# A change to a kernel

A Trainium2 kernel in raw Bass. Each change is traced through the code before it is run; then its result is given, and at the end why.

## The inputs

From the reference program:

~~~python
D_MODEL = 1024
BATCH = 1
SEQ = 1024
DEPTH = 2
GRID_W = 64
CTX_LEN = 256
ROPE_BASE = 10000.0
A_HEADS = 4
A_DQK = D_MODEL // (8 * A_HEADS)
A_DV = 2 * A_DQK
A_WIDTH = A_HEADS * A_DV
A_QK = A_HEADS * 2 * A_DQK
Q_BLOCK = 128
B_HEADS = 4
B_DK = D_MODEL // (4 * B_HEADS)
B_DV = D_MODEL // (4 * B_HEADS)
B_WIDTH = B_HEADS * B_DV
B_QK = B_HEADS * B_DK
RET_CHUNK = 128
RET_LOG_GAMMA = tuple(math.log(1.0 - 2.0 ** (-5 - h)) for h in range(B_HEADS))
C_GROUPS = 4
C_WIDTH = D_MODEL // 4
C_GW = C_WIDTH // C_GROUPS
POOL_WINDOWS = (2, 4, 8, 16)
D_WIDTH = D_MODEL // 4
CONV_K = 31
MIX_WIDTH = A_WIDTH + B_WIDTH + C_WIDTH + D_WIDTH
D_FF = ((8 * D_MODEL + 3 * 256 - 1) // (3 * 256)) * 256
COL_SIZES = (A_QK, A_WIDTH, B_QK, B_WIDTH, A_QK, B_QK, B_WIDTH, B_WIDTH, C_WIDTH, 2 * D_WIDTH)
CTX_COLS = A_QK + A_WIDTH + B_QK + B_WIDTH
IN_COLS = sum(COL_SIZES)
kernel_name = 'hybrid_diffusion_parallel_groups'
_drawn_inputs = setup_inputs
def setup_inputs(seed: int = 0) -> dict:
    key = jax.random.key(seed)
    ks = jax.random.split(key, 28)
    L, D = DEPTH, D_MODEL
    def nrm(k, shape, s):
        return jax.random.normal(k, shape, jnp.float32) * s
    def gain(k, shape):
        return 1.0 + 0.1 * jax.random.normal(k, shape, jnp.float32)
    return {
        'x': nrm(ks[0], (BATCH, SEQ, D), 1.0),
        'c': nrm(ks[1], (BATCH, D), 1.0),
        'ctx': nrm(ks[2], (BATCH, CTX_LEN, D), 1.0),
        'c_ctx': nrm(ks[3], (D,), 1.0),
        'w_ada': nrm(ks[4], (L, D, 6 * D), 0.5 * D ** -0.5),
        'b_ada': nrm(ks[5], (L, 6 * D), 0.02),
        'g_pre_mix': gain(ks[6], (L, D)),
        'g_post_mix': gain(ks[7], (L, D)),
        'g_pre_ffn': gain(ks[8], (L, D)),
        'g_post_ffn': gain(ks[9], (L, D)),
        'w_in': nrm(ks[10], (L, D, IN_COLS), D ** -0.5),
        'w_out': nrm(ks[11], (L, MIX_WIDTH, D), MIX_WIDTH ** -0.5),
        'lam_q1': nrm(ks[12], (L, A_DQK), 0.1),
        'lam_k1': nrm(ks[13], (L, A_DQK), 0.1),
        'lam_q2': nrm(ks[14], (L, A_DQK), 0.1),
        'lam_k2': nrm(ks[15], (L, A_DQK), 0.1),
        'g_subln': gain(ks[16], (L, A_DV)),
        'w_pool': nrm(ks[17], (L, C_GROUPS, C_GW, C_GW), C_GW ** -0.5),
        's_pool': 0.5 + 0.1 * jax.random.normal(ks[18], (L, C_WIDTH), jnp.float32),
        'conv_w': nrm(ks[19], (L, CONV_K, 1, D_WIDTH), CONV_K ** -0.5),
        'conv_b': nrm(ks[20], (L, D_WIDTH), 0.02),
        'conv_ln_g': gain(ks[21], (L, D_WIDTH)),
        'conv_ln_b': nrm(ks[22], (L, D_WIDTH), 0.02),
        'w_conv_out': nrm(ks[23], (L, D_WIDTH, D_WIDTH), D_WIDTH ** -0.5),
        'w_ffn_gate': nrm(ks[24], (L, D, D_FF), D ** -0.5),
        'w_ffn_up': nrm(ks[25], (L, D, D_FF), D ** -0.5),
        'w_ffn_down': nrm(ks[26], (L, D_FF, D), D_FF ** -0.5),
    }
def setup_inputs(seed=0):
    import zlib
    import numpy as np
    out = dict(_drawn_inputs(seed))
    spreads = {}
    factors = {'lam_q1': 26.857,
     'lam_k1': 5.361,
     'lam_q2': 8.0,
     'lam_k2': 200.0,
     'conv_b': 8.0,
     'conv_ln_g': 2.724,
     'conv_ln_b': 35.899,
     'g_subln': 3.816,
     's_pool': 3.522}
    for name, (base, spread) in spreads.items():
        noise = np.random.default_rng([zlib.crc32(name.encode()), seed]).standard_normal(out[name].shape)
        drawn = base * np.exp(spread * noise) if base else spread * noise
        out[name] = jnp.asarray(drawn.astype(out[name].dtype))
    for name, factor in factors.items():
        out[name] = (out[name] * factor).astype(out[name].dtype)
    return out
~~~

## The kernel

This version passes the check below. Parts that the changes do not touch are left out, as marked.

~~~python
import math
from contextlib import ExitStack
import numpy as np
import concourse.bass as bass
from concourse import mybir
ALU = mybir.AluOpType
ACT = mybir.ActivationFunctionType
AX = mybir.AxisListType
F32 = mybir.dt.float32
F16 = mybir.dt.float16
P = 128
D = 1024
KD = D // P
LAYERS = 2
CTX, LAT = 256, 1024
TOK = CTX + LAT
NTILE = TOK // P
# ... lines 18 to 25 left out
PADW = HALF + CTX + HALF + LAT + HALF
SEG = ((HALF, 0, CTX), (2 * HALF + CTX, CTX, LAT))
WS, XS = 64.0, 16.0
UNS = 1.0 / (WS * XS)
H, U, G, Y = 0, 8, 16, 24
CD_UNITS, B_UNITS, A_UNITS = 6, 10, 6
# ... lines 32 to 43 left out
def spans(t0):
    return [(a, min(a + 512, TOK)) for a in range(t0, TOK, 512)]
class Chain:
    def __init__(self, eng, s):
        self.eng, self.s, self.base, self.k = eng, s, 0, 0
    def link(self, ins):
        ins.then_inc(self.s, 1)
        self.k += 1
        self.eng.wait_ge(self.s, self.base + self.k)
    def enter(self, r, per):
        self.outer = self.base + self.k
        self.base, self.k = self.outer + r * per, 0
    def leave(self, n, per):
        assert self.k == per, (self.k, per)
        self.base, self.k = self.outer + n * per, 0
def build(nc, a, out):
    with ExitStack() as ctx:
        def sb(name, shape, dt=F32):
            return ctx.enter_context(nc.sbuf_tensor(name, shape, dt))
        def sem(name):
            return ctx.enter_context(nc.semaphore(name))
        R = sb("R", [P, 32, TOK])
        X = sb("X", [P, 4 * PADW])
        stage = sb("stage", [P, 2, KD, P])
        whi = sb("whi", [P, 2, KD, P], F16)
        wlo = sb("wlo", [P, 2, KD, P], F16)
        ident = sb("ident", [P, P])
        ones = sb("ones", [P, P])
        perm = sb("perm", [P, P])
        SW = sb("SW", [P, 768])
        T = sb("T", [P, 1024])
        small = sb("small", [P, LAYERS, SM_W])
# ... lines 76 to 81 stand in the diff
        nhalf = tiny[:, 0:1]
        epsv = tiny[:, 1:3]
        smax = tiny[:, 4:8].rearrange("p (b c) -> p b c", b=2)
        nbias = tiny[:, 8:12].rearrange("p (b c) -> p b c", b=2)
        den = tiny[:, 12:16].rearrange("p (b c) -> p b c", b=2)
        beta = tiny[:, 24:26]
        st8 = sb("st8", [P, 4, 8])
        rl, rinv = st8[:, 3, 0:4], st8[:, 3, 4:8]
        PS = ctx.enter_context(nc.psum_tensor("PS", [P, 8, 512], F32))
        R16 = R[:, :, :].rearrange("p r t -> p (r t)").bitcast(F16).rearrange("p (r t) -> p r t", r=32)
        PSF = PS[:, :, :].rearrange("p b t -> p (b t)")
        def hl(row, part, c0, c1):
            return R16[:, row, part * TOK + c0:part * TOK + c1]
        def hlr(row, n, part, c0, w):
            return R16[:, row:row + n, bass.ds(part * TOK + c0, w)]
        def slot(s, t0=0):
            return PSF[:, 1536 * s:1536 * s + TOK - t0]
# ... lines 99 to 101 left out
        def vv(l, kind, norm, stream, d):
            return vec[:, l, kind, norm, stream, d:d + 1]
        def xrow(i):
            return X[:, i * PADW:i * PADW + TOK]
# ... lines 106 to 132 left out
        PER_LAYER = dict(
# ... lines 134 to 136 left out
            states_zero=1, tr_ps=NTILE, v_tok=NTILE, k_tok=NTILE, vw=NTILE, kv_ps=NTILE, state=NTILE - 1, kv_fwd=NTILE - 1,
            state_fwd=NTILE - 1,
            sc_ps=NTILE, masked=NTILE, y_ps=NTILE, y_mid=NTILE, y_sq=NTILE, y_var=NTILE, y_pow=NTILE, y_norm=NTILE,
            yt_ps=NTILE, yb_sum=NTILE, yb_hi=NTILE, yb_done=NTILE,
            a_tab=64, perm_ps=12, rot=12, rot_hi=12, rot_lo=12, stk_ps=48, stk_act=24, stk_dve=24,
# ... lines 142 to 148 stand in the diff
        ffn_ring_landed = [sem(f"ffn_ring_landed{j}") for j in range(2)]
        ring_landed = [sem(f"ring_landed{j}") for j in range(3)]
        for l in range(LAYERS):
            for run in (("c", "l") if l < LAYERS - 1 else ("l",)):
                for n in "scores nbias exps w wt_ps wt_hi wt_lo pv o_sum o_var o_pow o_norm ot_ps ot_hi ot_done".split():
                    S[f"{n}_{run}{l}"] = sem(f"{n}_{run}_{l}")
        X16 = X[:, :].bitcast(F16)
# ... lines 156 to 167 left out
        def unit0(l, stage, part=0):
# ... lines 169 to 187 left out
        def row_lat(l, after_mix=True):
            return CTX if l == LAYERS - 1 else 0
        block = ctx.enter_context(nc.Block())
        B_ORDER = [1, 0] + list(range(NTILE - 1, CT - 1, -1))
        def fwd_products(i):
            return sum(t < NTILE - 1 for t in B_ORDER[:i + 1])
        def first_tok(l):
# ... lines 195 to 200 stand in the diff
            runs = [("l", CT, NTILE - CT, NTILE)]
            return runs if first_tok(l) else [("c", 0, CT, CT)] + runs
        def key_groups(nk):
            return [(g, min(4, nk - g)) for g in range(0, nk, 4)]
        def turned(p, w):
            return PS[:, 6, 0:w] if p < 2 else PSF[:, 1536 + TOK:1536 + TOK + w]
# ... lines 207 to 222 left out
        def pairs(eng, n, body, start=0):
            for i in range(2 * start):
                body(i, i, 0)
            if n > 2 * start + 2:
                with eng.Fori(start, n // 2 - 1) as r:
                    for j in range(2):
                        body(2 * r + j, j, r)
            for j in range(2):
                body(n - 2 + j, j, n // 2 - 1)
        @block.sync
        def _(sp):
            sp.dma_start(small[:, :, :], a["small"]).then_inc(S["smalls"], 16)
            sp.dma_start(csil[:, :, :], a["c2"]).then_inc(S["smalls"], 16)
# ... lines 236 to 248 stand in the diff
                             a["w_ada"][bass.ds(i + ADA_F0, 1)].rearrange("a p k m -> p (a k) m")
                             ).then_inc(ffn_ring_landed[j], 16)
            def stream(u0, n, K, src, then=None):
                start = 0
                if u0 == 0:
                    for j in range(2):
                        sp.dma_start(stage[:, j, 0:K, :], src[j]).then_inc(w_landed[j], 16)
# ... lines 256 to 258 left out
                with sp.Fori(start, n // 2) as r:
                    for j in range(2):
                        sp.wait_ge(S["w_lo"], 2 * r + (u0 + j - 1))
# ... lines 262 to 265 left out
            for l in range(LAYERS):
# ... lines 267 to 269 left out
                else:
                    sp.wait_ge(S["h_rows"], 2 * KD * l)
                    sp.wait_ge(S["stk_ps"], at("stk_ps", l-1) + 4 * 2 * (len(spans(0)) + len(spans(first_tok(l - 1)))))
                for j in range(2):
                    sp.dma_start(R[:, Y + j, :], a["cnt"][j]).then_inc(S["cd_tab"], 16)
# ... lines 275 to 279 left out
                for j in range(2):
                    sp.dma_start(xrow(2 + j), a["ropeB"][j]).then_inc(S["b_tab"], 16)
                sp.wait_ge(S["tr_ps"], at("tr_ps", l) + NTILE)
                sp.dma_start(RB[:, 0:1024], a["dmask"]).then_inc(S["d_tab"], 16)
                sp.wait_ge(S["yb_done"], at("yb_done", l) + NTILE - first_tok(l) // P)
                for j in range(2):
                    sp.dma_start(xrow(2 + j), a["ropeA"][j]).then_inc(S["a_tab"], 16)
# ... lines 287 to 291 left out
                sp.wait_ge(S["vec_ready"], 2 * l + 1)
# ... lines 293 to 303 left out
                for q, nf in enumerate(FPARTS):
                    gu, down = a["w_gu"][l][2 * f0:2 * (f0 + nf)], a[f"w_down{q}"][l]
                    if l or q:
                        stream(unit0(l, "gu", q), 2 * nf, KD, gu)
# ... lines 308 to 314 stand in the diff
                            modulation(j, j)
                        stream(unit0(l, "gu", q) + 2, 2 * nf - 2, KD, gu[2:2 * nf], lambda r, j: modulation(2 * r + (2 + j), j))
                        stream(unit0(l, "down", q), KD, nf, down, lambda r, j: modulation(2 * r + (2 * nf + j), j))
                    f0 += nf
            for d in range(KD):
                sp.wait_ge(S["h_rows"], 2 * KD * LAYERS - KD + d + 1)
                sp.dma_start(out[d], R[:, H + d, CTX:TOK]).then_inc(S["out_done"], 16)
            sp.wait_ge(S["out_done"], 16 * KD)
# ... lines 323 to 355 stand in the diff
                NG, keys = len(groups), nk * P
                def scores(r, h, c):
                    n = 4 * r + h
                    if not (isinstance(r, int) and n == 0):
                        pe.wait_ge(s("exps"), 2 * n + (c - 1))
                    if c and NG == 3 and not (isinstance(r, int) and n < 2):
# ... lines 362 to 367 left out
                def turn(r, h, p):
# ... lines 369 to 372 left out
                    if p == 2:
                        pe.wait_ge(s("exps"), 2 * n + 4 if not (isinstance(r, int) and n == 4 * nt - 1) else 2 * n + 2)
# ... lines 375 to 447 left out
            for i in range(ADA_FIRST):
                pe.wait_ge(ada_landed[i % 8], 32)
                for k in range(KD):
                    last = mm(PSF[:, 3072 + 2 * i:3074 + 2 * i], R[:, G + i, k * P:(k + 1) * P],
                              csil[:, k, :], start=(k == 0), stop=(k == KD - 1))
                last.then_inc(S["ada_used"], 1)
            pe.wait_ge(S["consts"], 32)
            for l in range(LAYERS):
# ... lines 456 to 464 stand in the diff
                pe.wait_ge(S["pooled"], at("pooled", l) + 2)
                for j in range(2):
                    for c, (c0, c1) in enumerate(sp0):
# ... lines 468 to 470 left out
                        mm(PS[:, 6 + n % 2, 0:c1 - c0], wpool[:, j, :], R[:, Y + 2 + j, c0:c1],
# ... lines 472 to 474 left out
                pe.wait_ge(S["slot_free"], u0 + 16)
# ... lines 476 to 516 left out
                def products(i):
                    pe.wait_ge(S["vw"], at("vw", l) + i + 1)
                    pe.wait_ge(S["k_tok"], at("k_tok", l) + i + 1)
                    if i >= 2:
                        pe.wait_ge(S["state"], at("state", l) + i - 1)
                        pe.wait_ge(S["kv_fwd"], at("kv_fwd", l) + fwd_products(i - 2))
                    for dr, vw in enumerate((T[:, 512:1024], vw_fwd)):
                        for q in range(2):
                            if (i < NTILE - 1, B_ORDER[i] < NTILE - 1)[dr]:
                                last = mm(PS[:, KV_BANKS[dr][i % 2], q * P:(q + 1) * P],
                                          T[:, (i % 2) * 256 + q * P:(i % 2) * 256 + (q + 1) * P],
                                          vw[:, (i % 2) * 256 + q * P:(i % 2) * 256 + (q + 1) * P], start=True, stop=True)
                    last.then_inc(S["kv_ps"], 1)
# ... lines 530 to 583 left out
                for u in range(A_UNITS):
                    gemm_unit(u0 + 16 + u, u % 2, KD, U, 0 if u < 2 or u >= 4 else t0)
                    for m, (i, c0, c1) in enumerate(rotary(l)):
                        if i == u - 1:
                            pe.wait_ge(S["slot_free"], u0 + 16 + u)
# ... lines 589 to 593 left out
                for n, (m, i, j, c0, c1) in enumerate(stacks(l)):
                    w = c1 - c0
                    pe.wait_ge(S["rot_lo"], at("rot_lo", l) + m + 1)
                    if n == 2:
                        pe.wait_ge(S["slot_free"], u0 + NIN)
# ... lines 599 to 614 left out
                pe.wait_ge(S["vt_done"], at("vt_done", l) + NTILE)
                for run, t_first, nt, nk in attend_runs(l):
                    attend(l, run, t_first, nt, nk)
                    pe.wait_ge(S[f"ot_done_{run}{l}"], nt)
# ... lines 619 to 638 stand in the diff
            A = nc.scalar.activation
            own = Chain(act, S["act_own"])
            def hi_part(v, j, K):
                act.wait_ge(w_landed[j], 8 * v + (16 - 8 * j))
                if not (isinstance(v, int) and v < 2):
                    act.wait_ge(S["units"], v - 1)
                A(whi[:, j, 0:K, :], stage[:, j, 0:K, :], ACT.Copy, scale=WS).then_inc(S["w_hi"], 1)
            def units(u0, n, evac):
                def body(i, j, r):
                    nxt = u0 + i + 1
                    if isinstance(i, int):
                        if nxt < len(UK):
                            hi_part(nxt, 1 - j, UK[nxt])
                    else:
                        hi_part(nxt, 1 - j, UK[u0 + 1])
# ... lines 654 to 677 stand in the diff
                NG, keys = len(groups), nk * P
                def exps(r, h, c):
                    n = 4 * r + h
                    act.wait_ge(s("nbias"), 2 * n + (c + 1))
                    if not (isinstance(r, int) and n < 2):
                        act.wait_ge(s("w"), n - 1)
                    A((P1, P2)[c][h % 2][:, 0:keys], slot(c)[:, 0:keys], ACT.Exp, scale=SCORE,
                      bias=nbias[:, h % 2, c:c + 1], accum_out=den[:, h % 2, c:c + 1]).then_inc(s("exps"), 1)
                def wt_hi(r, h, p):
# ... lines 687 to 692 left out
                    A(WTb(h, p)[:, 0, 0:w], turned(p, w), ACT.Copy).then_inc(s("wt_hi"), 1)
                def out_hi(r):
                    act.wait_ge(s("ot_ps"), r + 1)
                    A(hlr(Y, 2, 0, (t_first + r) * P, P), PS[:, 6, 0:256].rearrange("p (j t) -> p j t", j=2),
                      ACT.Copy, scale=sm(l, "g_sub")).then_inc(s("ot_hi"), 1)
# ... lines 698 to 717 left out
            A(T[:, 768:784], csil[:, :, :].rearrange("p k s -> p (k s)"), ACT.Tanh, scale=0.5).then_inc(S["c_tanh"], 1)
            act.wait_ge(S["lam_dots"], 1)
            A(lamv[:, 4:8], lamv[:, 0:4], ACT.Exp).then_inc(S["lam_exp"], 1)
            act.wait_ge(S["h_in"], 16 * KD)
            for d in range(KD):
                if d >= 2:
# ... lines 724 to 737 stand in the diff
                        last = A(dst[:, p0:p0 + n], slot(j, t0)[:, c0 - t0:c0 - t0 + n], kind,
                                 scale=UNS if r == 0 else UNS * 0.5)
                    last.then_inc(S["slot_free"], 1)
                for r in range(CD_UNITS // 2):
                    for j in range(2):
                        u = u0 + 2 * r + j
                        hi_part(u + 1, 1 - j, KD)
                        act.wait_ge(S["units"], u + 1)
# ... lines 746 to 748 left out
                units(u0 + 6, 4, lambda i, j, r: A(R[:, bass.ds(G + i, 1), :], slot(j), ACT.Copy,
                                                   scale=UNS).then_inc(S["slot_free"], 1))
                units(u0 + 10, 2, lambda i, j, r: A(R[:, G + 4 + i, t0:], slot(j, t0), ACT.Copy,
                                                    scale=UNS).then_inc(S["slot_free"], 1))
                units(u0 + 12, 4, lambda i, j, r: A(R[:, bass.ds(G + 6 + i, 1), t0:], slot(j, t0), ACT.Tanh,
                                                    scale=UNS * 0.5).then_inc(S["gate_tanh"], 1))
                for j in range(2):
                    for c, (c0, c1) in enumerate(sp0):
                        n = j * len(sp0) + c
                        act.wait_ge(S["pool_ps"], at("pool_ps", l) + n + 1)
                        A(hl(Y + 4 + j, 0, c0, c1), PS[:, 6 + n % 2, 0:c1 - c0], ACT.Copy,
                          scale=sm(l, "s_pool", j)).then_inc(S["pool_hi"], 1)
                for j in range(2):
                    act.wait_ge(S["centered"], at("centered", l) + j + 1)
                    A(xrow(j)[:, t0:], R[:, Y + 6 + j, t0:], ACT.Square).then_inc(S["cd_sq"], 1)
                act.wait_ge(S["var_ps"], at("var_ps", l) + 1)
                A(xrow(2)[:, t0:], slot(1, t0), ACT.Sqrt, scale=1.0 / 256, bias=epsv[:, 1:2]).then_inc(S["ln_root"], 1)
                for j in range(2):
                    act.wait_ge(S["zed"], at("zed", l) + j + 1)
                    A(xrow(j)[:, t0:], R[:, Y + 6 + j, t0:], ACT.Tanh, scale=0.5).then_inc(S["zed_tanh"], 1)
                for e in range(2):
                    for c, (c0, c1) in enumerate(sp0):
                        n = e * len(sp0) + c
                        act.wait_ge(S["pw_ps"], at("pw_ps", l) + n + 1)
                        A(hl(Y + 6 + e, 0, c0, c1), PS[:, 6 + n % 2, 0:c1 - c0], ACT.Copy,
                          scale=XS * 0.5).then_inc(S["pw_hi"], 1)
# ... lines 775 to 794 left out
                def gated_hi(n):
                    t = n + tq
                    act.wait_ge(S["yb_sum"], at("yb_sum", l) + n + 1)
                    A(hlr(Y + 2, 2, 0, t * P, P), R[:, G + 6:G + 8, t * P:(t + 1) * P], ACT.Copy,
                      scale=XS * 0.5 * UNS).then_inc(S["yb_hi"], 1)
                for n in range(NTILE - tq):
# ... lines 801 to 805 left out
                    A(SW[:, 0:512], ysum[n % 2], ACT.Square).then_inc(S["y_sq"], 1)
                for n in (NTILE - tq - 2, NTILE - tq - 1):
                    gated_hi(n)
                for v in range(A_UNITS):
                    u = u0 + 16 + v
                    hi_part(u + 1, 1 - v % 2, KD)
                    act.wait_ge(S["units"], u + 1)
                    if v < 4:
                        tr = 0 if v < 2 else t0
                        A(arow(v)[:, tr:TOK], slot(v % 2, tr), ACT.Copy, scale=UNS * XS).then_inc(S["slot_free"], 1)
                    elif v == 5:
                        for j in range(2):
                            A(arow(4 + j), slot(j), ACT.Copy, scale=UNS * XS).then_inc(S["slot_free"], 1)
                    for m, (i, c0, c1) in enumerate(rotary(l)):
                        if i == v - 1:
                            act.wait_ge(S["rot"], at("rot", l) + m + 1)
                            A(arow16(i, 2 * c0, c0 + c1), T[:, 512:512 + c1 - c0], ACT.Copy).then_inc(S["rot_hi"], 1)
                for n, (m, i, j, c0, c1) in enumerate(stacks(l)):
                    if n % 2 == 0:
                        act.wait_ge(S["stk_ps"], at("stk_ps", l) + n + 1)
                        A((Kst, Qst)[i // 2][:, 4 * (i % 2) + j, c0:c1], PS[:, STACK_BANKS[n % 4], 0:c1 - c0],
                          ACT.Copy).then_inc(S["stk_act"], 1)
                for t in range(NTILE):
                    act.wait_ge(S["vt_ps"], at("vt_ps", l) + t + 1)
                    A(Vst[:, t, :, 0, :], PS[:, VALUE_BANKS[t % 4], 0:256].rearrange("p (h e) -> p h e", h=HA),
                      ACT.Copy).then_inc(S["vt_hi"], 1)
                for run, t_first, nt, nk in attend_runs(l):
                    attend(l, run, t_first, nt, nk)
                def out_evac(i, j, r):
                    act.wait_ge(S["sq_used"], i + (KD * (4 * l + 1) - 1))
# ... lines 836 to 846 stand in the diff
                        if j == 0:
                            act.wait_ge(S["slot_free"], i + (unit0(l, "gu", q) - 1))
                            A(xrow(1)[:, t0:], slot(0, t0), ACT.Tanh, scale=UNS * 0.5).then_inc(S["g_tanh"], 1)
                        else:
                            act.wait_ge(S["slot_free"], i + (unit0(l, "gu", q) + 1))
                            A(hlr(G + r, 1, 0, t0, TOK - t0) if isinstance(r, int) else
                              R16[:, bass.ds(G + r, 1), t0:TOK], xrow(3)[:, t0:], ACT.Copy).then_inc(S["ffn_hi"], 1)
                    def down_evac(i, j, r):
                        if q == 0:
                            A(R[:, bass.ds(Y + i, 1), t0:], slot(j, t0), ACT.Copy, scale=UNS).then_inc(S["slot_free"], 1)
                        elif q == len(FPARTS) - 1:
                            act.wait_ge(S["slot_free"], i + (unit0(l, "down", q) + 1))
                            act.wait_ge(S["sq_used"], i + (KD * (4 * l + 3) - 1))
                            A(xrow(2 + j)[:, t0:], R[:, bass.ds(Y + i, 1), t0:], ACT.Square).then_inc(S["sq_ready"], 1)
# ... lines 861 to 870 stand in the diff
            RED = nc.vector.tensor_reduce
            own = Chain(dve, S["dve_own"])
            def lo_part(v, j, K):
                dve.wait_ge(S["w_hi"], v + 1)
                STT(wlo[:, j, 0:K, :], stage[:, j, 0:K, :], WS, whi[:, j, 0:K, :],
                    ALU.mult, ALU.subtract).then_inc(S["w_lo"], 1)
            def units(u0, n, evac, wait=True):
                def body(i, j, r):
                    nxt = u0 + i + 1
                    if isinstance(i, int):
                        if nxt < len(UK):
                            lo_part(nxt, 1 - j, UK[nxt])
                    else:
                        lo_part(nxt, 1 - j, UK[u0 + 1])
# ... lines 885 to 917 stand in the diff
                    last.then_inc(S["h_rows"], 1)
            def attend(l, run, t_first, nt, nk):
                s = lambda n: S[f"{n}_{run}{l}"]
                groups = key_groups(nk)
                NG, keys = len(groups), nk * P
                def maxima(r, h, c):
# ... lines 924 to 928 left out
                    TS(nbias[:, h % 2, c:c + 1], smax[:, h % 2, c:c + 1], -SCORE, lamv[:, 12 + l:13 + l] if c == 0 else None,
                       ALU.mult, ALU.add if c == 0 else ALU.bypass).then_inc(s("nbias"), 1)
# ... lines 931 to 935 left out
                def combine(r, h):
# ... lines 937 to 944 left out
                    STT(Wt[h % 2][:, 0:keys], P2[h % 2][:, 0:keys], beta[:, 0:1], P1[h % 2][:, 0:keys],
                        ALU.mult, ALU.add).then_inc(s("w"), 1)
# ... lines 947 to 997 left out
            def modulation(group, first, n, col):
# ... lines 999 to 1003 left out
                for b in range(n // KD):
                    l, m = divmod(first // KD + b, 6)
                    norm, kind = divmod(m, 3)
# ... lines 1007 to 1016 left out
                last.then_inc(S["vec_ready"], 1)
# ... lines 1018 to 1020 left out
            RED(lamv[:, 0:4], T[:, 256:384].rearrange("p (m e) -> p m e", m=4), AX.X, ALU.add).then_inc(S["lam_dots"], 1)
# ... lines 1022 to 1024 left out
            TS(cs, cs, 0.5, None, ALU.mult).then_inc(S["csil"], 1)
# ... lines 1026 to 1029 left out
            own.link(TT(lamv[:, 8:10], e2[:, :, 0], e2[:, :, 1], ALU.subtract))
            own.link(TT(lamv[:, 14:16], s2[:, :, 0], s2[:, :, 1], ALU.max))
            for l in range(LAYERS):
                own.link(TS(lamv[:, 10 + l:11 + l], lamv[:, 8 + l:9 + l], -1.0, -LAM_INIT[l], ALU.mult, ALU.add))
                own.link(TS(sm(l, "g_sub"), sm(l, "g_sub"), XS * (1.0 - LAM_INIT[l]), None, ALU.mult))
# ... lines 1035 to 1040 stand in the diff
                t0 = first_tok(l)
                sp0 = spans(t0)
                u0 = unit0(l, "in")
                scale_rows(l, 0, 0)
                for i in range(CD_UNITS):
                    lo_part(u0 + i + 1, (i + 1) % 2, KD)
                dve.wait_ge(S["slot_free"], u0 + 6)
# ... lines 1048 to 1056 left out
                def tap(n):
                    for x, (j, (p0, c0, w)) in enumerate(lanes):
# ... lines 1059 to 1061 left out
                        if isinstance(n, int) and n == 0:
                            TS(acc, src, wv, sm(l, "conv_b", j), ALU.mult, ALU.add).then_inc(S["conv"], 1)
                        else:
                            dve.wait_ge(S["conv"], at("conv", l) + NL * n + (x + 1 - NL))
                            STT(acc, src, wv, acc, ALU.mult, ALU.add).then_inc(S["conv"], 1)
                tap(0)
                def b_step(first_tap, gate, row0):
                    def f(i, j, r):
                        for x in range(3):
                            tap(3 * i + (first_tap + x))
                        if gate:
                            dve.wait_ge(S["gate_tanh"], at("gate_tanh", l) + i + 1)
                            row = R[:, bass.ds(G + 6 + i, 1), t0:]
# ... lines 1075 to 1220 left out
                for v in range(A_UNITS):
                    lo_part(u0 + 16 + v + 1, (v + 1) % 2, KD)
                    for m, (i, c0, c1) in enumerate(rotary(l)):
                        if i != v - 1:
                            continue
                        w, row = c1 - c0, arow(i)
# ... lines 1227 to 1254 left out
                for q, nf in enumerate(FPARTS):
                    def ffn_evac(i, j, r):
# ... lines 1257 to 1259 left out
                        else:
                            dve.wait_ge(S["units"], i + (unit0(l, "gu", q) + 1))
                            dve.wait_ge(S["slot_free"], i + unit0(l, "gu", q))
                            STT(xrow(3)[:, t0:], xrow(2)[:, t0:], 2.0 ** -17, slot(1, t0), ALU.mult, ALU.mult).then_inc(S["slot_free"], 1)
                            dve.wait_ge(S["ffn_hi"], at("ffn_hi", l) + r + (done + 1))
                            TT(R16[:, bass.ds(G + r, 1), TOK + t0:2 * TOK], xrow(3)[:, t0:].rearrange("p (a t) -> p a t", a=1),
                               R16[:, bass.ds(G + r, 1), t0:TOK], ALU.subtract).then_inc(S["ffn_lo"], 1)
                    def down_evac(i, j, r):
                        if q:
                            dve.wait_ge(S["units"], i + (unit0(l, "down", q) + 1))
                            row = R[:, bass.ds(Y + i, 1), t0:]
                            STT(row, slot(j, t0).rearrange("p (a t) -> p a t", a=1), UNS, row,
                                ALU.mult, ALU.add).then_inc(S["slot_free"], 1)
# ... lines 1273 to 1275 left out
                if l == 0:
                    modulation(2, ADA_F0, ADA_FFN, 3072)
                    dve.wait_ge(S["vec_ready"], 3)
# ... lines 1279 to 1283 left out
        def _(pool):
            TT = nc.gpsimd.tensor_tensor
            own = Chain(pool, S["pool_own"])
            def add_squares(inst, t0):
                for d in range(KD):
                    q = KD * inst + d
# ... lines 1290 to 1308 stand in the diff
                gaps = [(0, HALF), (HALF + CTX, HALF), (PADW - HALF, HALF)] if not t0 else \
                    [(0, 2 * HALF + CTX), (PADW - HALF, HALF)]
                for g0, n in gaps:
# ... lines 1312 to 1316 left out
                for j in range(2):
                    pool.wait_ge(S["slot_free"], u0 + 1 + j)
# ... lines 1319 to 1337 left out
                for n in range(NTILE - t0 // P):
                    pool.wait_ge(S["y_var"], at("y_var", l) + n + 1)
                    TT(st8[:, 2, :], st8[:, 3, :], nhalf[:, 0:1].to_broadcast([P, 8]), ALU.pow).then_inc(S["y_pow"], 1)
                for run, t_first, nt, nk in attend_runs(l):
                    with pool.Fori(0, nt) as r:
# ... lines 1343 to 1350 stand in the diff
    row, col = (tok // 64).astype(f), (tok % 64).astype(f)
    def rope(d):
        nf = d // 4
        inv = (f(10000.0) ** (-np.arange(nf, dtype=f) / f(nf))).astype(f)
        ang = np.concatenate([row[:, None] * inv, col[:, None] * inv], axis=-1).astype(f)
# ... lines 1356 to 1374 left out
    rtab = np.zeros((P, 18))
# ... lines 1376 to 1386 left out
        for n, c0 in ((CTX, 0), (LAT, CTX)):
# ... lines 1388 to 1441 left out
~~~

## The check

Each version is built for the chip and then run in the instruction-level simulator with its race detector on. The run must end, and the outputs must be finite and agree with the reference within bounds. A version can fail by a data race, a semaphore race, a deadlock, NaN or inf, wrong values, a read of memory that it has not written, or a refusal by the build. The simulator fills memory that was never written with NaN and refuses most reads of bytes that still belong to an earlier tile.

## Change 1, to the kernel above

~~~diff
--- before.py
+++ after.py
@@ -76,6 +76,7 @@
         vec = sb("vec", [P, LAYERS, 3, 2, 2, KD])
         csil = sb("csil", [P, KD, 2])
         bada = sb("bada", [P, 48])
+        per_tok = sb("per_tok", [P, 2, NTILE])
         tiny = sb("tiny", [P, 44])
         lamv = tiny[:, 8:24]
         rtab = tiny[:, 26:44]
@@ -142,7 +143,7 @@
             vt_ps=NTILE, vt_hi=NTILE, vt_done=NTILE, g_tanh=NF, ffn_hi=NF, ffn_lo=NF)
         S = {n: sem(n) for n in
              ("consts smalls b_ada csil c_tanh lam_dots lam_exp ada_used vec_ready small_const w_hi w_lo units "
-              "slot_free act_own dve_own pool_own h_in out_done sq_ready sq_used sumsq root u_scaled u_hi u_done h_rows").split()}
+              "slot_free act_own dve_own pool_own h_in out_done sq_ready sq_used sumsq mean_sq root diag spread inv y_scaled u_scaled u_pool u_shifted u_hi u_done h_rows").split()}
         S |= {n: sem(n) for n in PER_LAYER}
         ada_landed = [sem(f"ada_landed{i}") for i in range(8)]
         w_landed = [sem(f"w_landed{j}") for j in range(2)]
@@ -195,6 +196,14 @@
             return CTX if l == LAYERS - 1 else 0
         def segs(l):
             return SEG[1:] if first_tok(l) else SEG
+        POOL_ROWS = (3, 6)
+        SUMMED = [0, 1, 3, 5, 7]
+        def by_vector(base, d):
+            return base // KD * (KD - len(POOL_ROWS)) + sum(x not in POOL_ROWS for x in range(d + 1))
+        def by_pool(base, d):
+            return base // KD * len(POOL_ROWS) + sum(x in POOL_ROWS for x in range(d + 1))
+        def wrow(d):
+            return xrow((2, 3, 0)[d % 3])
         def streams(t0):
             return [(0, CTX, TOK)] if t0 else [(1, 0, CTX), (0, CTX, TOK)]
         def attend_runs(l):
@@ -236,13 +245,13 @@
             sp.dma_start(T[:, 0:256], a["lam"]).then_inc(S["smalls"], 16)
             sp.dma_start(bada[:, 0:ADA_FIRST], a["b_ada"][:, 0:ADA_FIRST]).then_inc(S["b_ada"], 16)
             sp.dma_start(ones[:, :], a["ones"]).then_inc(S["smalls"], 16)
+            for name, dst in (("ident", ident), ("rtab", rtab)):
+                sp.dma_start(dst[:, :], a[name]).then_inc(S["consts"], 16)
             for d in range(KD):
                 sp.dma_start(R[:, H + d, :], a["x"][d]).then_inc(S["h_in"], 16)
             for i in range(ADA_FIRST):
                 sp.dma_start(R[:, G + i, 0:1024].rearrange("p (k m) -> p k m", k=KD), a["w_ada"][i]
                              ).then_inc(ada_landed[i % 8], 16)
-            for name, dst in (("ident", ident), ("rtab", rtab)):
-                sp.dma_start(dst[:, :], a[name]).then_inc(S["consts"], 16)
             def modulation(i, j):
                 sp.wait_ge(S["ada_used"], i + (ADA_F0 - 1))
                 sp.dma_start(ffn_ring[j].rearrange("p (k m) -> p k m", k=KD),
@@ -308,7 +317,7 @@
                         stream(unit0(l, "down", q), KD, nf, down)
                     else:
                         stream(unit0(l, "gu", q), 2, KD, gu[0:2])
-                        sp.wait_ge(S["sumsq"], 3)
+                        sp.wait_ge(S["u_done"], 2 * KD)
                         sp.wait_ge(S["vec_ready"], 2)
                         sp.dma_start(bada[:, 0:ADA_FFN], a["b_ada"][:, ADA_F0:ADA_F0 + ADA_FFN]).then_inc(S["b_ada"], 16)
                         for j in range(2):
@@ -323,33 +332,56 @@
         @block.tensor
         def _(pe):
             mm = nc.tensor.matmul
-            def gemm_unit(u, j, K, row0, t0):
+            def gemm_unit(u, j, K, row0, t0, rows_from=None):
                 pe.wait_ge(S["w_lo"], u + 1)
                 if not (isinstance(u, int) and u < 2):
                     pe.wait_ge(S["slot_free"], u - 1)
+                def products(k, c0, c1):
+                    for q, (w, part) in enumerate(((whi, 0), (whi, 1), (wlo, 0))):
+                        last = mm(slot(j, t0)[:, c0 - t0:c1 - t0], w[:, j, k, :], hl(row0 + k, part, c0, c1),
+                                  start=(k == 0 and q == 0), stop=(k == K - 1 and q == 2))
+                    return last
+                if rows_from is None:
+                    for c0, c1 in spans(t0):
+                        for k in range(K):
+                            last = products(k, c0, c1)
+                else:
+                    for k in range(K):
+                        pe.wait_ge(S["u_done"], rows_from + k + 1)
+                        for c0, c1 in spans(t0):
+                            last = products(k, c0, c1)
+                last.then_inc(S["units"], 1)
+            def gemm(u0, n, K, row0, t0, then=lambda i, j, r: None, rows_from=None):
+                def body(i, j, r):
+                    first = isinstance(i, int) and i == 0
+                    gemm_unit(i + u0, j, K, row0, t0, rows_from if first else None)
+                    then(i, j, r)
+                pairs(pe, n, body, start=int(u0 == 0 or rows_from is not None))
+            def per_token(row, t0, d):
+                for x in range((TOK - t0) // P):
+                    last = mm(PS[:, 7, x * KD + d:x * KD + d + 1], row[:, t0 + x * P:t0 + (x + 1) * P], ones[:, 0:1],
+                              start=True, stop=True)
+                return last
+            def spread(inst, t0):
+                pe.wait_ge(S["diag"], inst + 1)
                 for c0, c1 in spans(t0):
-                    o = slot(j, t0)[:, c0 - t0:c1 - t0]
-                    for k in range(K):
-                        for q, (w, part) in enumerate(((whi, 0), (whi, 1), (wlo, 0))):
-                            last = mm(o, w[:, j, k, :], hl(row0 + k, part, c0, c1),
-                                      start=(k == 0 and q == 0), stop=(k == K - 1 and q == 2))
-                last.then_inc(S["units"], 1)
-            def gemm(u0, n, K, row0, t0, then=lambda i, j, r: None):
-                def body(i, j, r):
-                    gemm_unit(i + u0, j, K, row0, t0)
-                    then(i, j, r)
-                pairs(pe, n, body, start=int(u0 == 0))
+                    last = mm(slot(0, t0)[:, c0 - t0:c1 - t0], ones[:, :], xrow(1)[:, c0:c1], start=True, stop=True)
+                last.then_inc(S["spread"], 1)
+            def sum_rows(inst, t0):
+                if inst in SUMMED:
+                    pe.wait_ge(S["sq_used"], KD * (inst + 1))
+                    per_token(xrow(0), t0, 0).then_inc(S["sumsq"], 1)
+                else:
+                    for d in range(KD):
+                        pe.wait_ge(S["sq_ready"], KD * inst + d + 1)
+                        per_token(xrow(2 + d % 2), t0, d).then_inc(S["sq_used"], 1)
+                spread(inst, t0)
             def ffn_modulation(i, j, turn):
                 pe.wait_ge(ffn_ring_landed[j], 16 * turn + 16)
                 for k in range(KD):
                     last = mm(PSF[:, bass.ds(2 * i + 3072, 2)], ffn_ring[j][:, k * P:(k + 1) * P], csil[:, k, :],
                               start=(k == 0), stop=(k == KD - 1))
                 last.then_inc(S["ada_used"], 1)
-            def sum_rows(inst, t0):
-                pe.wait_ge(S["sq_used"], KD * (inst + 1))
-                for c0, c1 in spans(t0):
-                    last = mm(slot(0, t0)[:, c0 - t0:c1 - t0], ones[:, :], xrow(0)[:, c0:c1], start=True, stop=True)
-                last.then_inc(S["sumsq"], 1)
             def attend(l, run, t_first, nt, nk):
                 s = lambda n: S[f"{n}_{run}{l}"]
                 groups = key_groups(nk)
@@ -456,9 +488,9 @@
                 t0 = first_tok(l)
                 sp0 = spans(t0)
                 u0 = unit0(l, "in")
+                pe.wait_ge(S["inv"], 4 * l + 1)
+                gemm(u0, CD_UNITS, KD, U, t0, rows_from=2 * KD * l)
                 pe.wait_ge(S["u_done"], 2 * KD * l + KD)
-                pe.wait_ge(S["root"], 4 * l + 1)
-                gemm(u0, CD_UNITS, KD, U, t0)
                 gemm(u0 + 6, 4, KD, U, 0)
                 gemm(u0 + 10, 6, KD, U, t0)
                 pe.wait_ge(S["cd_tab"], at("cd_tab", l) + 64)
@@ -619,20 +651,20 @@
                 gemm(unit0(l, "out"), KD, KD, Y, t0)
                 pe.wait_ge(S["slot_free"], unit0(l, "out") + KD)
                 sum_rows(4 * l + 1, t0)
-                pe.wait_ge(S["root"], 4 * l + 2)
+                pe.wait_ge(S["inv"], 4 * l + 2)
                 sum_rows(4 * l + 2, t0)
-                pe.wait_ge(S["u_done"], 2 * KD * (l + 1))
+                pe.wait_ge(S["inv"], 4 * l + 3)
                 for q, nf in enumerate(FPARTS):
                     with_ada = l == 0 and q == 0
                     gemm(unit0(l, "gu", q), 2 * nf, KD, U, t0,
-                         *([ffn_modulation] if with_ada else []))
+                         *([ffn_modulation] if with_ada else []), **({} if q else {"rows_from": 2 * KD * l + KD}))
                     pe.wait_ge(S["ffn_lo"], at("ffn_lo", l) + sum(FPARTS[:q + 1]))
                     gemm(unit0(l, "down", q), KD, nf, G, t0,
                          *([lambda i, j, r: ffn_modulation(i + 2 * nf, j, r + nf)] if with_ada else []))
                 pe.wait_ge(S["slot_free"], unit0(l + 1, "in"))
                 sum_rows(4 * l + 3, t0)
                 if l < LAYERS - 1:
-                    pe.wait_ge(S["root"], 4 * l + 4)
+                    pe.wait_ge(S["inv"], 4 * l + 4)
                     sum_rows(4 * l + 4, t0)
         @block.scalar
         def _(act):
@@ -654,24 +686,20 @@
                     act.wait_ge(S["units"], nxt)
                     evac(i, j, r)
                 pairs(act, n, body)
-            def root(inst, t0):
-                act.wait_ge(S["sumsq"], inst + 1)
-                A(xrow(1)[:, t0:], slot(0, t0), ACT.Sqrt, scale=1.0 / D, bias=epsv[:, 0:1]).then_inc(S["root"], 1)
+            def spread_out(inst, t0):
+                act.wait_ge(S["spread"], inst + 1)
+                A(xrow(1)[:, t0:], slot(0, t0), ACT.Copy).then_inc(S["inv"], 1)
             def squares_of_h(inst, t0, first_rows):
                 for d in range(KD):
                     q = KD * inst + d
                     act.wait_ge(S["h_rows"], first_rows + d + 1)
                     act.wait_ge(S["sq_used"], q - 1)
                     A(xrow(2 + d % 2)[:, t0:], R[:, H + d, t0:], ACT.Square).then_inc(S["sq_ready"], 1)
-            def modulate(l, norm, t0):
+            def modulated_hi(l, norm, t0):
+                base = KD * (2 * l + norm)
                 for d in range(KD):
-                    act.wait_ge(S["u_scaled"], KD * (2 * l + norm) + d + 1)
-                    row = xrow(2 + d % 2)
-                    for st, c0, c1 in streams(t0):
-                        last = A(row[:, c0:c1], row[:, c0:c1], ACT.Identity,
-                                 scale=vv(l, 0, norm, st, d), bias=vv(l, 1, norm, st, d))
-                    own.link(last)
-                    A(hl(U + d, 0, t0, TOK), row[:, t0:], ACT.Copy).then_inc(S["u_hi"], 1)
+                    act.wait_ge(S["u_shifted"], base + d + 1)
+                    A(hl(U + d, 0, t0, TOK), wrow(d)[:, t0:], ACT.Copy).then_inc(S["u_hi"], 1)
             def attend(l, run, t_first, nt, nk):
                 s = lambda n: S[f"{n}_{run}{l}"]
                 groups = key_groups(nk)
@@ -724,14 +752,13 @@
                     act.wait_ge(S["sq_used"], d - 1)
                 A(xrow(2 + d % 2), R[:, H + d, :], ACT.Square).then_inc(S["sq_ready"], 1)
             act.wait_ge(S["small_const"], 3)
-            root(0, 0)
             hi_part(0, 0, UK[0])
+            spread_out(0, 0)
             for l in range(LAYERS):
                 t0 = first_tok(l)
                 sp0 = spans(t0)
                 u0 = unit0(l, "in")
-                act.wait_ge(S["vec_ready"], 2 * l + 1)
-                modulate(l, 0, t0 * 0)
+                modulated_hi(l, 0, 0)
                 def cd_evac(i, j, r):
                     kind, dst = ((ACT.Copy, Gpad[:, 2 + j, :]), (ACT.Tanh, Gpad[:, j, :]), (ACT.Copy, Xpad[:, j, :]))[r]
                     for p0, c0, n in segs(l):
@@ -836,11 +863,10 @@
                     A(xrow(2 + j)[:, t0:], slot(j, t0), ACT.Square, scale=UNS).then_inc(S["sq_ready"], 1)
                     A(R[:, bass.ds(U + i, 1), t0:], slot(j, t0), ACT.Copy, scale=UNS).then_inc(S["slot_free"], 1)
                 units(unit0(l, "out"), KD, out_evac)
-                root(4 * l + 1, t0)
+                spread_out(4 * l + 1, t0)
                 squares_of_h(4 * l + 2, t0, 2 * KD * l)
-                root(4 * l + 2, t0)
-                act.wait_ge(S["vec_ready"], 2 * l + 2)
-                modulate(l, 1, t0)
+                spread_out(4 * l + 2, t0)
+                modulated_hi(l, 1, t0)
                 done = 0
                 for q, nf in enumerate(FPARTS):
                     def ffn_evac(i, j, r):
@@ -861,10 +887,10 @@
                     units(unit0(l, "gu", q), 2 * nf, ffn_evac)
                     units(unit0(l, "down", q), KD, down_evac)
                     done += nf
-                root(4 * l + 3, t0)
+                spread_out(4 * l + 3, t0)
                 if l < LAYERS - 1:
                     squares_of_h(4 * l + 4, t0, 2 * KD * l + KD)
-                    root(4 * l + 4, t0)
+                    spread_out(4 * l + 4, t0)
         @block.vector
         def _(dve):
             TS, TT, STT = nc.vector.tensor_scalar, nc.vector.tensor_tensor, nc.vector.scalar_tensor_tensor
@@ -885,33 +911,52 @@
                     evac(i, j, r)
                 pairs(dve, n, body)
             def inverse_root(inst, t0):
+                n = (TOK - t0) // P
+                if inst in SUMMED:
+                    dve.wait_ge(S["sumsq"], SUMMED.index(inst) + 1)
+                    total = PS[:, 7, 0:n * KD:KD]
+                else:
+                    dve.wait_ge(S["sq_used"], KD * (inst + 1))
+                    total = per_tok[:, 1, 0:n]
+                    own.link(RED(total, PS[:, 7, 0:n * KD].rearrange("p (t d) -> p t d", d=KD), AX.X, ALU.add))
+                TS(per_tok[:, 0, 0:n], total, 1.0 / D, 1e-6, ALU.mult, ALU.add).then_inc(S["mean_sq"], 1)
                 dve.wait_ge(S["root"], inst + 1)
-                own.link(nc.vector.reciprocal(xrow(1)[:, t0:], xrow(1)[:, t0:]))
+                if inst:
+                    dve.wait_ge(S["inv"], inst)
+                TT(xrow(1)[:, t0:].rearrange("p (t c) -> p t c", c=P),
+                   ident[:, :].rearrange("p (t c) -> p t c", t=1).to_broadcast([P, n, P]),
+                   per_tok[:, 1, 0:n].rearrange("p (t c) -> p t c", c=1).to_broadcast([P, n, P]),
+                   ALU.mult).then_inc(S["diag"], 1)
+                dve.wait_ge(S["inv"], inst + 1)
             def scale_rows(l, norm, t0):
                 base = KD * (2 * l + norm)
                 def lo(d):
                     dve.wait_ge(S["u_hi"], base + d + 1)
-                    TT(hl(U + d, 1, t0, TOK), xrow(2 + d % 2)[:, t0:], hl(U + d, 0, t0, TOK),
+                    TT(hl(U + d, 1, t0, TOK), wrow(d)[:, t0:], hl(U + d, 0, t0, TOK),
                        ALU.subtract).then_inc(S["u_done"], 1)
                 for d in range(KD):
+                    if d not in POOL_ROWS:
+                        if d >= 3:
+                            dve.wait_ge(S["u_done"], base + d - 2)
+                        TT(wrow(d)[:, t0:], R[:, H + d, t0:], xrow(1)[:, t0:], ALU.mult).then_inc(S["u_scaled"], 1)
                     if d >= 2:
-                        dve.wait_ge(S["u_done"], base + d - 1)
-                    else:
-                        dve.wait_ge(S["sq_used"], KD * (4 * l + 2 * norm + 1))
-                    TT(xrow(2 + d % 2)[:, t0:], R[:, H + d, t0:], xrow(1)[:, t0:], ALU.mult).then_inc(S["u_scaled"], 1)
-                    if d:
-                        lo(d - 1)
+                        lo(d - 2)
+                lo(KD - 2)
                 lo(KD - 1)
             def add_to_h(l, norm, row0, t0):
-                TT(R[:, row0, t0:], R[:, row0, t0:], xrow(1)[:, t0:], ALU.mult).then_inc(S["dve_own"], 1)
-                own.k += 1
+                base = KD * (2 * l + norm)
+                def scale(d):
+                    if d < KD and d not in POOL_ROWS:
+                        TT(R[:, row0 + d, t0:], R[:, row0 + d, t0:], xrow(1)[:, t0:], ALU.mult).then_inc(S["dve_own"], 1)
+                        own.k += 1
+                scale(0)
                 for d in range(KD):
                     mark = own.base + own.k
-                    if d + 1 < KD:
-                        TT(R[:, row0 + d + 1, t0:], R[:, row0 + d + 1, t0:], xrow(1)[:, t0:],
-                           ALU.mult).then_inc(S["dve_own"], 1)
-                        own.k += 1
-                    dve.wait_ge(S["dve_own"], mark)
+                    scale(d + 1)
+                    if d in POOL_ROWS:
+                        dve.wait_ge(S["y_scaled"], by_pool(base, d))
+                    else:
+                        dve.wait_ge(S["dve_own"], mark)
                     for st, c0, c1 in streams(t0):
                         last = STT(R[:, H + d, c0:c1], R[:, row0 + d, c0:c1], vv(l, 2, norm, st, d),
                                    R[:, H + d, c0:c1], ALU.mult, ALU.add)
@@ -1035,6 +1080,7 @@
                 own.link(TS(sm(l, "s_pool", 0, 2), sm(l, "s_pool", 0, 2), XS, None, ALU.mult))
             own.link(TS(lamv[:, 12:14], lamv[:, 14:16], 0.0, -1.0, ALU.max, ALU.mult))
             lo_part(0, 0, UK[0])
+            dve.wait_ge(S["consts"], 32)
             inverse_root(0, 0)
             modulation(0, 0, ADA_FIRST, 3072)
             for l in range(LAYERS):
@@ -1290,19 +1336,46 @@
                     pool.wait_ge(S["sq_ready"], q + 1)
                     if d == 0:
                         if inst:
-                            pool.wait_ge(S["sumsq"], inst)
+                            pool.wait_ge(S["sumsq"], SUMMED.index(inst))
                         nc.gpsimd.tensor_copy(xrow(0)[:, t0:], xrow(2)[:, t0:]).then_inc(S["sq_used"], 1)
                     else:
                         pool.wait_ge(S["sq_used"], q)
                         TT(xrow(0)[:, t0:], xrow(0)[:, t0:], xrow(2 + d % 2)[:, t0:], ALU.add).then_inc(S["sq_used"], 1)
+            def root(inst, t0):
+                n = (TOK - t0) // P
+                pool.wait_ge(S["mean_sq"], inst + 1)
+                TT(per_tok[:, 1, 0:n], per_tok[:, 0, 0:n], nhalf[:, 0:1].to_broadcast([P, n]), ALU.pow).then_inc(S["root"], 1)
+            def scale_y(l, norm, row0, t0):
+                pool.wait_ge(S["inv"], 4 * l + 2 * norm + 2)
+                for d in POOL_ROWS:
+                    TT(R[:, row0 + d, t0:], R[:, row0 + d, t0:], xrow(1)[:, t0:], ALU.mult).then_inc(S["y_scaled"], 1)
+            def modulate(l, norm, t0):
+                base = KD * (2 * l + norm)
+                pool.wait_ge(S["inv"], 4 * l + 2 * norm + 1)
+                pool.wait_ge(S["vec_ready"], 2 * l + norm + 1)
+                for d in range(KD):
+                    row = wrow(d)
+                    if d in POOL_ROWS:
+                        pool.wait_ge(S["u_done"], base + d - 2)
+                        TT(row[:, t0:], R[:, H + d, t0:], xrow(1)[:, t0:], ALU.mult).then_inc(S["u_pool"], 1)
+                        pool.wait_ge(S["u_pool"], by_pool(base, d))
+                    else:
+                        pool.wait_ge(S["u_scaled"], by_vector(base, d))
+                    for st, c0, c1 in streams(t0):
+                        last = nc.gpsimd.tensor_scalar(row[:, c0:c1], row[:, c0:c1], vv(l, 0, norm, st, d),
+                                                       vv(l, 1, norm, st, d), ALU.mult, ALU.add)
+                    last.then_inc(S["u_shifted"], 1)
             pool.memset(nhalf[:, :], -0.5).then_inc(S["small_const"], 1)
             pool.memset(epsv[:, 0:1], 1e-6).then_inc(S["small_const"], 1)
             pool.memset(epsv[:, 1:2], 1e-5).then_inc(S["small_const"], 1)
             pool.memset(beta[:, :], 0.0)
+            pool.wait_ge(S["small_const"], 3)
             add_squares(0, 0)
+            root(0, 0)
             for l in range(LAYERS):
                 t0 = first_tok(l)
                 u0 = unit0(l, "in")
+                modulate(l, 0, 0)
                 pool.wait_ge(S["u_done"], 2 * KD * l + KD)
                 if l:
                     pool.wait_ge(S["slot_free"], u0)
@@ -1343,8 +1416,16 @@
                         pool.wait_ge(S[f"o_var_{run}{l}"], r + 1)
                         TT(st8[:, 2, 0:4], st8[:, 1, 0:4], nhalf[:, 0:1].to_broadcast([P, 4]),
                            ALU.pow).then_inc(S[f"o_pow_{run}{l}"], 1)
-                for inst in range(4 * l + 1, 4 * l + (5 if l < LAYERS - 1 else 4)):
-                    add_squares(inst, t0)
+                add_squares(4 * l + 1, t0)
+                root(4 * l + 1, t0)
+                scale_y(l, 0, U, t0)
+                root(4 * l + 2, t0)
+                modulate(l, 1, t0)
+                add_squares(4 * l + 3, t0)
+                root(4 * l + 3, t0)
+                scale_y(l, 1, Y, t0)
+                if l < LAYERS - 1:
+                    root(4 * l + 4, t0)
 def _tables():
     f = np.float32
     tok = np.arange(LAT)
~~~

### Trace

1. Hunks in order.
- `per_tok` [P,2,NTILE] is added (80 bytes per partition).
- Seven semaphores are added: `mean_sq diag spread inv y_scaled u_pool u_shifted`.
- Helpers: `POOL_ROWS`, `SUMMED`, `by_vector`, `by_pool`, `wrow`, which rotates xrow 2,3,0.
- sync: `ident`/`rtab` load earlier; the `bada` refill waits on `u_done` 16.
- tensor: `gemm_unit` gains `rows_from`; `per_token` writes bank 7; `spread` writes slot 0; waits move from `root` to `inv`.
- scalar: `spread_out` and `modulated_hi`; `hi_part(0,0)` goes first.
- vector: `inverse_root`, `scale_rows`, `add_to_h`, and a `consts` wait.
- gpsimd: `root`, `scale_y`, `modulate`, new order.

2. Space and semaphores. Growth is 80 bytes; `SM_W` is left out, so the total cannot be formed. Named semaphores rise by seven. `PER_LAYER` is partly unseen, but the printed names leave room under the 256 on the core, of which some are reserved.

3. Start-up: can tensor, vector, scalar and sync wait in a ring? `sum_rows(0,0)` must lie in the unseen lines before the `ADA_FIRST` loop, and it now waits on `diag` 1. Vector reaches `inverse_root(0,0)` after `lo_part(0,0)`, which needs `w_hi` 1. Scalar now runs `hi_part(0, 0, UK[0])` before `spread_out`, so it needs only `w_landed[0]` 16.

4. Could sync hold that stage load behind `ada_used`? The stream call is unseen, but layer 1 bounds its place: the last down unit of layer 0 runs `hi_part(nxt...)` for unit 0 of layer 1 before its evacuation, while sync's else branch waits `h_rows` 16, which comes later still. A stream after that branch would already hang, so the stream precedes it, and with u0 = 0 both stage loads go out with no wait shown ahead of them. No ring follows.

5. Arithmetic of instance 0. `per_token(xrow(0), t0, 0)` runs ten matmuls with 128 token columns stationary and `ones[:, 0:1]` moving; each gives [128,1] in bank 7, column 8x. Each uses start and stop. The Trainium skill states that the first matmul flag clears bits and not data over the bank, so earlier columns survive. `PS[:, 7, 0:n*KD:KD]` selects those 10. For d = 0..7 in instances 2, 4, 6 the columns are 8x+d, and RED over d gives the sum. Scaling, pow −0.5 and the ident product give a diagonal per token block; ones.T times it repeats 1/rms on every partition. At t0 = 256, n = 8 and blocks begin at t0 in all three places. `per_tok` is written before each read: `mean_sq` orders vector to gpsimd, `root` orders it back. `nhalf` is covered by `small_const` 3, `ident` by `consts` 32.

6. Does bank 7 collide? Vector reads it after `sumsq` or `sq_used`; tensor then waits on `diag`, and before the next instance on `inv`, after that read. `ffn_modulation` writes from column 3072, bank 6. Mid-layer modulation columns are in unseen lines and are not guessed at.

7. `sumsq`: instances 0,1,3,5,7 make it 1..5. Vector waits index+1; gpsimd's copy waits index, e.g. instance 5 waits 3, so instance 3's read of xrow 0 is over.

8. `sq_used` now has two incrementers. Gpsimd raises it 0→16, tensor 16→24, gpsimd 24→32. Tensor starts after waiting for 16; gpsimd restarts after `modulate(l,1)`, whose `inv` follows vector's wait for 24. Scalar's first down wait of 23 is met by ordered increments. The phases are disjoint.

9. `scale_rows` by hand, base 0. Vector writes xrow 2, 3, 0 for d = 0,1,2, then lo(0). Gpsimd d=3 waits `u_done` 1 and takes xrow 2; `u_pool` 1 separates its multiply from its shift. Vector d=4 waits `u_done` 2 for xrow 3; `by_vector` is 4, the fourth `u_scaled`. d=5 waits 3, lo(3) needs `u_hi` 4, supplied by gpsimd's d=3. Gpsimd d=6 waits 4 for xrow 2. Vector d=7 waits 5 for xrow 3, then lo(5), lo(6), lo(7). Each `u_done` d follows `u_hi` d, so both readers have left the row. No cycle.

10. Which wait vanished here? The `sq_used` wait before the first writes of xrow 2 and 3. `dve.wait_ge(S["inv"], inst + 1)` replaces it: `inv` follows tensor's `spread`, which follows the last square's reader. xrow 0 is held by the same chain; its old reader was the preceding sum.

11. `add_to_h`: at d=3 and d=6 vector waits `y_scaled` 1 and 2 (base 8 gives 3, 4). At d=7 `mark` covers scale(7). Gpsimd's `scale_y` waits `inv` 4l+2 or 4l+4, behind tensor's `slot_free` wait, so rows U or Y are complete. Both gpsimd reads of xrow 1 finish before vector writes the next diagonal.

12. `gemm_unit` with rows: k outside, spans inside, leaves three accumulation groups open in slot 0, in banks 0, 1, 2 (at t0 = 256, banks 0 and 1). Different banks do not clear each other's bits. `u_done` thresholds are 16l+k+1 and 16l+8+k+1, matching the bases. `pairs` with start 1 does units 0,1 statically, loop r from 1, then the last pair; for n = 6 that is 0,1 / 2,3 / 4,5. Slot 0 is free, since `inv` 4l+1 or 4l+3 follows scalar's copy.

13. Act's dropped `vec_ready` waits reappear in gpsimd as 2l+norm+1, the same values 1,2,3,4. Scalar's former bias/scale work is now gpsimd `tensor_scalar` on SBUF with [P,1] operands; no gpsimd operand is in PSUM.

14. Sync waiting `u_done` 16: `gu[0:2]` is streamed first, and `scale_rows(0,1)` needs nothing more from sync. The old `sumsq` 3 would now mean instance 3, after the FFN, so the substitution avoids a hang. Gpsimd order `add_squares, root, scale_y, root, modulate` follows vector's order as far as printed.

15. Weighing. No printed line yields a fault. The riskiest new access is the shared reuse of xrow 2, 3, 0 by three engines, closed by `dve.wait_ge(S["u_done"], base + d - 2)` and its gpsimd twin; next is the 3-D `to_broadcast`, whose shapes agree. The forecast is a pass, with doubt left for unseen bank 7 users and start-up lines.

Verdict before the run: it passes the check (chance of passing: 83 in 100).

### Result

The version passed the check.

## Why change 1 passed

A near version deadlocked:

~~~text
DeadlockException: Deadlock detected!
simulate(): machine quiescent with 31 timeline(s) still parked — deadlock:
  core 0 I-11532: parked on SemWait { wait: SyncWait { sync_type: semaphore, id: 125, ant_name: Some("spread"), wait_mode: sem_ge_imm, wait_value: Some(1), wait_reg: None }, receive_overhead_ns: 8 }
  core 0 I-13787: parked on SemWait { wait: SyncWait { sync_type: semaphore, id: 110, ant_name: Some("w_hi"), wait_mode: sem_ge_imm, wait_value: Some(1), wait_reg: None }, receive_overhead_ns: 7 }
[cut]
~~~

From that version to this one:

~~~diff
--- before.py
+++ after.py
@@ -753,6 +753,6 @@
                 A(xrow(2 + d % 2), R[:, H + d, :], ACT.Square).then_inc(S["sq_ready"], 1)
             act.wait_ge(S["small_const"], 3)
+            hi_part(0, 0, UK[0])
             spread_out(0, 0)
-            hi_part(0, 0, UK[0])
             for l in range(LAYERS):
                 t0 = first_tok(l)
~~~

The easiest place to break was scalar's start-up order. Before the change, `root(0, 0)` could precede `hi_part(0, 0, UK[0])`: it waited on `sumsq`, and `sum_rows` got that from squares and gpsimd's sums, not from vector.

Now `spread_out(0, 0)` waits `spread` 1. Tensor's `spread` waits `diag` 1, and vector raises `diag` inside `inverse_root(0, 0)`. In vector's program that stands after `lo_part(0, 0, UK[0])`, which waits `w_hi` 1. Only scalar's `hi_part` raises `w_hi`.

With `hi_part(0, 0, UK[0])` first, scalar needs just `w_landed[0]` at 16 (`8 * v + (16 - 8 * j)` at zero), so the chain runs straight: `w_hi`, `lo_part`, `diag`, `spread`, `inv`.

The near version has the two calls swapped. Its message shows waits parked on `spread` at 1 and `w_hi` at 1, the two ends of that ring. The tensor wait on `diag` is not in the printed part of the message, so that link comes from the code. The deciding rule, also from the code: an engine parked at a wait does not reach an increment placed later in its own program.

The trace in hindsight. Step 3 decided it: it saw `hi_part(0, 0, UK[0])` ahead of `spread_out` and vector's need for `w_hi` 1, the same ring the near version closes, though it stopped short of naming the swapped order as the hang.



Step 4 inferred the place of the unseen first stream call, step 2 left the semaphore total partly uncounted, step 3 placed `sum_rows(0,0)` in unseen lines, and step 6 left the mid-layer users of bank 7 open. The pass settles these for the simulator: the build accepted the kernel, the first stage load arrived, and no conflict was reported. Nothing was run on a chip.

To carry over. When a change puts another engine into a chain that a start-up wait depends on, list what that engine waits for earlier in its own program, and check that the waiting engine issues those increments before its wait.
